# A change to a kernel

A Trainium2 kernel in raw Bass. Each change is traced through the code before it is run; then its result is given, and at the end why.

## The inputs

From the reference program:

~~~python
D_MODEL = 1024
BATCH = 1
SEQ = 256
DEPTH = 2
DEC_BATCH = 8
DEC_SEQ = 4
PAST_LEN = 256
PAGE_SIZE = 128
HEAD_DIM = 64
H_A = 8
H_B = 8
MIX_W_EVEN = (H_A + H_B) * HEAD_DIM
DIL_PATTERNS = ((128, 1), (512, 4), (2048, 16))
WINDOW_MAX = 2048
DIL_Q_BLOCK = 64
SB_Q_BLOCK = 128
SB_BIAS_INIT = -6.0
H_C = 4
DK_C = 128
DV_C = 128
H_D = 16
P_D = 64
N_D = 64
G_D = 4
D_INNER_D = H_D * P_D
CONV_W = 4
CONV_DIM = D_INNER_D + 2 * G_D * N_D
MIX_W_ODD = H_C * DV_C + D_INNER_D
IN_W_ODD = 2 * H_C * DK_C + 2 * H_C * DV_C + D_INNER_D + CONV_DIM + H_D
CHUNK = 64
D_FF = 2816
N_EXPERTS = 8
TOP_K = 2
D_FF_E = 3584
N_EVEN = (DEPTH + 1) // 2
N_ODD = DEPTH // 2
EPS = 1e-6
kernel_name = 'hybrid_dilated_stickbreak_hgrn2_mamba2_step'
~~~

The reference program's inputs, by name, type and shape:

~~~text
x_prompt: float32 [1, 256, 1024]
x_sample: float32 [8, 4, 1024]
cache_win_k: float32 [8, 1, 256, 8, 64]
cache_win_v: float32 [8, 1, 256, 8, 64]
cache_sb_k: float32 [20, 1, 128, 8, 64]
cache_sb_v: float32 [20, 1, 128, 8, 64]
page_table: int32 [8, 2]
state_hgrn: float32 [8, 1, 4, 128, 128]
state_ssm: float32 [8, 1, 16, 64, 64]
state_conv: float32 [8, 1, 3, 1536]
norm_mix_even: float32 [1, 1024]
w_in_even: float32 [1, 1024, 3072]
w_out_even: float32 [1, 1024, 1024]
sb_bias: float32 [1, 8]
norm_ffn_even: float32 [1, 1024]
w1_ffn: float32 [1, 1024, 2816]
w3_ffn: float32 [1, 1024, 2816]
w2_ffn: float32 [1, 2816, 1024]
norm_mix_odd: float32 [1, 1024]
w_in_odd: float32 [1, 1024, 4624]
hgrn_lb_logits: float32 [2, 512]
hgrn_gain: float32 [1, 512]
conv_w: float32 [1, 4, 1536]
conv_b: float32 [1, 1536]
dt_bias: float32 [1, 16]
a_log: float32 [1, 16]
d_skip: float32 [1, 16]
ssm_gain: float32 [1, 1024]
w_out_odd: float32 [1, 1536, 1024]
norm_ffn_odd: float32 [1, 1024]
w_router: float32 [1, 1024, 8]
we1: float32 [1, 8, 1024, 3584]
we3: float32 [1, 8, 1024, 3584]
we2: float32 [1, 8, 3584, 1024]
norm_final: float32 [1024]
~~~

## The kernel

This version passes the check below. Parts that the changes do not touch are left out, as marked.

~~~python
# ... lines 1 to 4 stand in the diff
F32 = mybir.dt.float32
F32R = mybir.dt.float32r
I32 = mybir.dt.int32
ALU = mybir.AluOpType
ACT = mybir.ActivationFunctionType
AX = mybir.AxisListType.X
P = 128
D = 1024
DC = D // P
TP = 256
NB, NT = 8, 4
TS = NB * NT
T = TP + TS
TILES = ((0, P), (P, P), (TP, TS))
# ... lines 19 to 26 left out
HM = 16
NE = 8
FE = 3584
FEC = FE // P
EPS = 1e-6
# ... lines 32 to 35 left out
CAP = 96
GROUP = 32
# ... lines 38 to 44 left out
FIRST_DOWNS = 4
DOWN_SLOTS = 7
IN_ODD_BLOCKS = (6, 7, 8, 9, 1, 0, 3, 4, 5, 2)
DIL_PATTERNS = ((128, 1), (512, 4), (2048, 16))
VEC = {"norm_mix_even": 0, "norm_ffn_even": 8, "norm_mix_odd": 16, "norm_ffn_odd": 24, "norm_final": 32,
# ... lines 50 to 66 left out
    within = p % GROUP - GROUP
# ... lines 68 to 96 left out
    core = {k: np.asarray(v, np.float32) for k, v in c.items()}
# ... lines 98 to 131 left out
    at, out = 0, {}
# ... lines 133 to 136 left out
class Count:
    def __init__(self, sem):
        self.sem, self.total, self.base = sem, 0, 0
    def up(self, by=1):
        self.total += by
        return self.sem, by
    def at(self, n):
        assert self.base + n > 0
        return self.sem, self.base + n
    def all(self):
        return self.sem, self.total
class Kernel:
    def __init__(self, nc, ctx, ins, outs, core, attn):
        self.nc, self.ins, self.outs = nc, ins, outs
        self.ctx = ctx
# ... lines 152 to 154 left out
        self.ps = ctx.enter_context(nc.psum_tensor("ps", [P, 8, 512], F32))
        self.residual = self.sb(ctx, "residual", [P, DC, T])
        self.act = self.sb(ctx, "act", [P, DC, T])
        self.core = self.sb(ctx, "core", [P, self.core_n])
# ... lines 159 to 162 left out
    def sb(self, ctx, name, shape, dt=F32, **side):
        return ctx.enter_context(self.nc.sbuf_tensor(name, shape, dt, **side))
# ... lines 165 to 175 left out
    def count(self, name):
# ... lines 177 to 186 stand in the diff
    def const(self, name):
        a, b = self.core_at[name]
        return self.core[:, a:b]
# ... lines 190 to 192 left out
    def weight_blocks(self):
        i = self.ins
        cols = lambda w, a, n: (w[0].rearrange("(k p) n -> p k n", p=P)[:, :, a:a + n], "cols", n)
        rows = lambda w, a, n: (w[0].rearrange("(k p) n -> p k n", p=P)[:, a:a + n, :], "rows", n)
# ... lines 197 to 211 left out
    def stream(self, sp, upto):
        for n in range(self.issued, min(upto, len(self.blocks))):
            src, how, width = self.blocks[n]
# ... lines 215 to 218 left out
            if how == "pair":
                for w, name in enumerate(("w1_ffn", "w3_ffn")):
                    part = self.ins[name][0].rearrange("(k p) n -> p k n", p=P)[:, :, 256 * src:256 * src + 256]
# ... lines 222 to 229 left out
    def __init__(self, k, gain, parts, rstd, lead=0):
        self.k, self.parts, self.rstd, self.first, self.lead = k, parts, rstd, VEC[gain], lead
        self.rounded, self.rest = k.count("x_rounded"), k.count("x_rest")
        self.squared, self.folded, self.summed = k.count("squared"), k.count("sq"), k.count("sum")
# ... lines 234 to 245 left out
    def square(self, act):
        for n in range(2):
            at = slice(4 * n, 4 * n + 4)
            act.activation(self.k.act[:, at, :], self.k.residual[:, at, :], ACT.Square).then_inc(*self.squared.up())
# ... lines 250 to 302 left out
        at = slice(2 * n, 2 * n + 2)
# ... lines 304 to 309 left out
class GroupNorm:
    def __init__(self, k, x, rs):
        self.k, self.x, self.rs, self.scaled = k, x, rs, k.count("out")
        self.root = k.count("root")
    def roots(self, act, banks):
        for n, bank in enumerate(banks):
            act.activation(self.rs[:, 2 + n, :], self.k.ps[:, bank, 0:T], ACT.Ln, scale=1.0 / 256, bias=EPS).then_inc(*self.root.up())
        for n in range(2):
            act.wait_ge(*self.root.at(n + 1))
            act.activation(self.rs[:, 2 + n, :], self.rs[:, 2 + n, :], ACT.Exp, scale=-0.5).then_inc(*self.root.up())
    def scale(self, dve, j):
        y = self.x[:, j, :]
        if j == 4:
            dve.wait_ge(*self.root.at(4))
        dve.scalar_tensor_tensor(y, y, self.k.vec[:, 52 + j:53 + j], self.rs[:, j // 2, :], ALU.mult, ALU.mult).then_inc(*self.scaled.up())
class Split:
# ... lines 326 to 336 left out
        for h, (n, _, _, _) in enumerate(self.halves):
# ... lines 338 to 352 left out
    def round_hi(self, act, h):
        if h >= len(self.halves):
            return
        n, first, raw, _ = self.halves[h]
# ... lines 357 to 367 left out
    def products(self, pe, out, h, cols, rows, x, first, last, source=None, lo_at=None):
# ... lines 369 to 381 left out
class RouterHead:
    def __init__(self, k, work, early_up):
        self.k, self.early_up = k, early_up
        flat = k.act[:, :, :].rearrange("p c t -> p (c t)")
        self.rows = [flat[:, 0:D], flat[:, D:2 * D]]
        self.wr = flat[:, 2 * D:2 * D + 64].rearrange("p (c e) -> p c e", c=DC)
        self.lg = flat[:, 2 * D + 64:2 * D + 88].rearrange("p (i e) -> p i e", i=3)
        self.chosen = flat[:, 2 * D + 88:2 * D + 112].rearrange("p (i e) -> p i e", i=3)
# ... lines 390 to 397 stand in the diff
        self.wr_in, self.weighted, self.scored, self.turned, self.added, self.step = (k.count(n) for n in (
            "late_in", "weighted", "scored", "turned", "residual_added", "dve_step"))
    def turned_at(self, i, u):
        return self.k.ps[0:TILES[i][1], 1 + 3 * u + i, :]
    def load(self, sp):
        k = self.k
        sp.dma_start(self.wr, k.ins["w_router"][0].rearrange("(c p) e -> p c e", p=P)).then_inc(*self.wr_in.up(16))
        sp.dma_start(self.gain, k.ins["norm_ffn_odd"][0].unsqueeze(0).broadcast_to([P, D])).then_inc(*self.gains_in.up(16))
        sp.dma_start(self.last_gain, k.ins["norm_final"].unsqueeze(0).broadcast_to([P, D])).then_inc(*self.gains_in.up(16))
        for q in range(4):
            src = k.ins["norm_ffn_odd"][0].rearrange("(c q r) -> q c r", q=4, r=GROUP)[q:q + 1]
            sp.dma_start(self.gain_of_quarter[GROUP * q:GROUP * q + GROUP, :].rearrange("p (c r) -> p c r", c=DC), src.broadcast_to([GROUP, DC, GROUP]))\
# ... lines 410 to 420 stand in the diff
        k = self.k
# ... lines 422 to 432 stand in the diff
        for i, (a, n) in enumerate(TILES):
# ... lines 434 to 443 stand in the diff
            self.turn(pe, 0)
            self.turn(pe, 1)
# ... lines 446 to 471 stand in the diff
        k, lg, gt, eq, chosen = self.k, self.lg, self.gt, self.eq, self.chosen
        def then(ins):
# ... lines 474 to 482 stand in the diff
        then(dve.tensor_tensor(eq[:, :, :, :], other, mine, ALU.is_equal))
        earlier = k.const("earlier_expert").rearrange("p (e f) -> p e f", e=NE).unsqueeze(1).broadcast_to([P, 3, NE, NE])
        then(dve.tensor_tensor(eq[:, :, :, :], eq[:, :, :, :], earlier, ALU.mult))
# ... lines 486 to 493 stand in the diff
    last = len(halves) - 1
    with ExitStack() as s:
# ... lines 496 to 498 left out
        piece = lambda buf, p: buf[:, :, D // PIECES * p:D // PIECES * p + D // PIECES]
        if source:
# ... lines 501 to 507 stand in the diff
                if source:
                    source.store_states(sp)
# ... lines 510 to 515 stand in the diff
                    if h or not norm:
                        sp_.await_hi(pe, h)
                    for m in range(DC):
# ... lines 519 to 525 left out
                        if hidden and h == 0 and m == 2 * ((total - 1) % 4):
                            pe.wait_ge(*hidden.scaled.at(2))
                        if hidden and h == last and m == 0:
                            pe.wait_ge(*hidden.rest.at(1))
# ... lines 530 to 536 left out
            def _(act):
                for h in range(len(halves)):
                    if source and h >= source.made:
                        act.wait_ge(*source.room)
                        act.wait_ge(*norm.scaled.at(2 * (h - source.made) + 2))
                        source.round_pair(act, h)
                    if norm and h == 0:
                        norm.roots(act, source.sum_banks)
                        for p in range(EARLY_PIECES, PIECES):
                            act.copy(piece(sp_.view(sp_.hi, 0), p), piece(halves[0][2], p)).then_inc(*sp_.hi_done.up())
                    elif h >= sp_.made:
                        sp_.round_hi(act, h)
                    if hidden and h == 1:
# ... lines 550 to 557 stand in the diff
                        act.wait_ge(*added.at(m + 1))
                        late.round_chunk(act, m, k.residual[:, m, :])
            @block.vector
            def _(dve):
# ... lines 562 to 582 left out
                for m in range(DC):
                    dve.wait_ge(*half_done.at(last + m + 1))
                    dve.tensor_tensor(k.residual[:, m, :], k.residual[:, m, :], k.ps[:, m, 0:T],
# ... lines 586 to 594 stand in the diff
    return eng.copy(out, in_) if eng.engine == mybir.EngineType.Activation else eng.tensor_copy(out, in_)
def stage_load_qkv(k, qkv, keys, bias, bias8, pages):
# ... lines 597 to 601 left out
    with ExitStack() as s:
        tok = k.sb(s, "tok", [P, 3, D])
        rows = k.sb(s, "rows", [P, P])
        parts = parts_of(k, s, "_qkv", DC)
        rstd = k.sb(s, "rstd_qkv", [P, T])
        const_in, vec_in, x_in, x_late, second_in = (k.count(n) for n in ("const_in", "vec_in", "x_in", "rows_in", "late_in"))
        turned, copied, vec_ready = k.count("turned"), k.count("copied"), k.count("first_ready")
# ... lines 609 to 611 left out
        norm = LateNorm(k, "norm_mix_even", parts, rstd)
        with k.stage() as block:
            sp_.start()
            @block.sync
            def _(sp):
                prompt = ins["x_prompt"][0].rearrange("(t p) d -> p t d", p=P)
                first = ins["w_in_even"][0].rearrange("(k p) n -> p k n", p=P)
# ... lines 619 to 636 left out
                def turn(c):
                    if c >= 6:
                        pe.wait_ge(*copied.at(c - 5))
                        pe.wait_ge(*norm.rest.at(c - 5))
                    for i, (a, n) in enumerate(TILES):
                        mm = pe.transpose(k.ps[:, bank_of(c), a:a + n], tok[0:n, i, P * c:P * c + P], ident[0:n, 0:n])
                    mm.then_inc(*turned.up())
# ... lines 644 to 711 left out
                def keep(c):
                    dve.wait_ge(*norm.rounded.at(c + 1))
                    dve.tensor_copy(k.residual[:, c, :], k.ps[:, bank_of(c), 0:T]).then_inc(*copied.up())
# ... lines 715 to 742 left out
def stage_attention(k, qkv, v_tokens, k_tokens, keys, soft0, prob, x, own, bias, bias8, pages):
# ... lines 744 to 746 left out
    W_S = PAST + TS
# ... lines 748 to 764 left out
        scored, taken, z_ready, exped, shifted, weighed, turned, copied, mixed, out = (k.count(n) for n in (
            "scored", "scores_taken", "z_ready", "exped", "shifted", "weighed", "turned", "copied", "mixed", "mixed_out"))
        copied_late, scaled, summed = k.count("copied_odd"), k.count("scaled"), k.count("summed")
        placed, keys_turned, scored_s, z_ready_s, exped_s, shifted_s, weighed_s, turned_s, copied_s, mixed_s, masked_s, collected_s, out_s = (k.count(n) for n in (
            "placed", "keys_turned", "scored_s", "z_ready_s", "exped_s", "shifted_s", "weighed_s", "turned_s", "copied_s", "mixed_s",
            "masked_s", "collected_s", "out_s"))
        keys_copied = (k.count("keys_copied_act"), k.count("keys_copied_dve"))
        keys_in = [k.count(f"keys_in{b}") for b in range(4)]
        vals_in, pages_in, bias_in, biased, zeroed = (k.count(n) for n in ("vals_in", "pages_in", "bias_in", "row_bias", "zeroed"))
        act_step, dve_step, v_stored = k.count("act_step"), k.count("dve_step"), k.count("stored")
# ... lines 775 to 845 left out
                def turn(i):
                    if i == 0:
                        pe.wait_ge(*weighed.at(1))
                        for eng in range(2):
                            pe.wait_ge(*kv_copied[eng].at(6))
                    if i >= 1:
                        pe.wait_ge(*copied.at(i))
                    if i >= 3:
                        pe.wait_ge(*copied_late.at(sum(steps[n][1] for n in range(i))))
                    if i >= 1:
                        pe.wait_ge(*weighed.at(i + 1))
                    for kt in range(steps[i][1] + 1):
                        for j in range(4):
                            mm = pe.transpose(k.ps[:, 2 + kt, P * j:P * j + P], prob[:, i % 2, j, P * kt:P * kt + P], ident)
                    mm.then_inc(*turned.up())
# ... lines 861 to 999 left out
                def then(ins, sig=dve_step):
                    ins.then_inc(*sig.up())
                    dve.wait_ge(*sig.all())
# ... lines 1003 to 1184 left out
                def then(ins, sig=act_step):
                    ins.then_inc(*sig.up())
                    act.wait_ge(*sig.all())
# ... lines 1188 to 1336 left out
    done, added = k.count("product_done"), k.count("residual_added")
# ... lines 1338 to 1377 left out
    norm.lead = -LAST
class Hidden:
    def __init__(self, k, s, parts, norm):
        self.k, self.parts, self.norm = k, parts, norm
        self.pair = [k.sb(s, f"hidden_pair{n}", [P, 2, T]) for n in range(2)]
        self.done, self.scaled, self.gated, self.made = (k.count(n) for n in ("pair_done", "scaled", "gated", "hidden_made"))
        self.rounded, self.rest, self.before = k.count("rounded"), k.count("rest"), 0
# ... lines 1385 to 1403 left out
    def take(self, dve, m):
        dve.wait_ge(*self.rounded.at(self.nth(m)))
        dve.tensor_tensor(self.parts[1][:, m, :], self.pair[m % 2][:, 1, :], self.parts[0][:, m, :].bitcast(F32), ALU.subtract)\
           .then_inc(*self.rest.up())
def stage_ffn_up(k, norm, weights, hidden):
    first, SUM = 8, 7
# ... lines 1410 to 1470 left out
    hidden.before = FC - 1
Q, F_, V, G, Z, X, DT = 0, 4, 8, 12, 16, 24, 36
# ... lines 1473 to 1476 left out
    first = 25
    done, out = k.count("product_done"), (k.count("even_out"), k.count("odd_out"))
    dt_block, halves, x, rstd, SUM, HELD = IN_ODD_BLOCKS.index(9), in_odd_halves(k), norm.parts, norm.rstd, 6, -norm.lead
# ... lines 1480 to 1485 left out
    lb_max, lb_exp, sigmoids, scaled = (k.count(n) for n in ("lb_max", "lb_exp", "sigmoids", "scaled"))
    old, decay, last = dta["old"], dta["decay"], dta["last"]
    par_in, raw_ready, log_ready, a_ready, dt_done, sums, ended, diffed = (k.count("d_" + n) for n in (
        "par_in", "raw", "log", "a", "dt", "sums", "ended", "diff"))
    act_step, dve_step = k.count("act_step"), k.count("dve_step")
    acum, wend = dta["acum"], dta["wend"]
    f, keep = proj[:, F_:F_ + 4, :], hg["k"]
# ... lines 1493 to 1573 left out
                def then(ins):
                    ins.then_inc(*act_step.up())
                    act.wait_ge(*act_step.all())
# ... lines 1577 to 1633 left out
                def then(ins, sig=dve_step):
                    ins.then_inc(*sig.up())
                    dve.wait_ge(*sig.all())
# ... lines 1637 to 1730 left out
def stage_hgrn(k, proj, hg, mixed_out, dt, dta, par):
    q, v, gate = proj[:, Q:Q + 4, :], proj[:, V:V + 4, :], proj[:, G:G + 4, :]
    k0, q0, decay = hg["k"], hg["q"], dta["decay"]
    dtt, at_s, last = dta["tok"], dta["tok_s"], dta["last"]
# ... lines 1735 to 1738 left out
    dve_step = k.count("dve_step")
    with ExitStack() as s:
# ... lines 1741 to 1788 left out
        SIDE, SUM = (6, 7, 4, 2, 6, 7, 6, 7), (3, 5, 4)
# ... lines 1790 to 1822 left out
                def then(ins, sig=dve_step):
                    ins.then_inc(*sig.up())
                    dve.wait_ge(*sig.all())
# ... lines 1826 to 1911 left out
                def square(n):
                    dst = (prompt_of(sq)[:, 0:512], prompt_of(sq)[:, 512:1024], sample_of(sq))[n]
                    act.wait_ge(*n_["y_dot"].at(n + 1))
                    act.activation(dst, k.ps[:, n, 0:dst.shape[1]], ACT.Square, scale=P ** -0.5).then_inc(*n_["sq"].up())
# ... lines 1916 to 2139 left out
    rows = dta["rows_dram"].ap()[4 * n:4 * n + 4, :].unsqueeze(0).broadcast_to([P, 4, TP])
# ... lines 2141 to 2143 left out
    dtt, at_s, rows, rows_s, ebc = (dta[x] for x in ("tok", "tok_s", "rows", "rows_s", "ebc"))
    first_out = 4
    dve_step = k.count("dve_step")
# ... lines 2147 to 2338 left out
                def then(ins, sig=dve_step):
                    ins.then_inc(*sig.up())
                    dve.wait_ge(*sig.all())
                def score(j):
                    m = dec[j % 4]
                    dve.wait_ge(*n_["exp"].at(j + 1))
                    dve.tensor_tensor(m[:, :, :], m[:, :, :], gm[:, j // 2, :].unsqueeze(1).broadcast_to([P, 2, 384]), ALU.mult)\
                       .then_inc(*n_["scores"].up())
                def take(j):
                    y = mixed_out[:, first_out + j, 0:TP]
                    dve.wait_ge(*n_["y_dot"].at(j + 1))
                    dve.tensor_tensor(y, k.ps[:, 5 + j % 2, 0:TP], proj[:, Z + j, 0:TP], ALU.mult).then_inc(*n_["y_taken"].up())
# ... lines 2351 to 2371 left out
                dve.tensor_tensor(by_skip[:, :, :], k.const("ident").unsqueeze(1).broadcast_to([P, 8, P]),
                                  dta["skip"][:, :].unsqueeze(2).broadcast_to([P, 8, P]), ALU.mult).then_inc(*skip_made.up())
# ... lines 2374 to 2438 left out
                dve.tensor_tensor(mixed_out[:, first_out:first_out + 8, TP:T], ys[:, :, :], proj[:, Z:Z + 8, TP:T], ALU.mult).then_inc(*n_["scaled"].up())
# ... lines 2440 to 2469 left out
                def square(j):
                    act.wait_ge(*n_["y_taken"].at(j + 1))
                    act.activation(dta["sq"][:, j, 0:TP], mixed_out[:, first_out + j, 0:TP], ACT.Square).then_inc(*n_["sq"].up())
# ... lines 2473 to 2526 left out
        source.made, source.room = 2, dta["statep_stored"]
        source.sum_banks = SUM_BANKS[2:]
# ... lines 2529 to 2535 left out
def load_up(k, sp, moe, e, b):
    n, which, c = b // 16, ("we1", "we3")[b // 8 % 2], b % 8
    sp.dma_start(moe["up_ring"][:, c, :], up_block(k, e, n, which, c)).then_inc(k.count(f"up_loaded{c}").sem, 16)
def load_down(k, sp, moe, e, r):
    at = r % DOWN_SLOTS
    dst = moe["down_ring"][:, at, :].rearrange("p (a d) -> p a d", a=2)
    sp.dma_start(dst, down_block(k, e, r)).then_inc(k.count(f"down_loaded{at}").sem, 16)
def gather(k, pool, moe, at):
    xn = moe["xn_dram"].ap().rearrange("t (q n) -> (t q) n", q=4)
# ... lines 2545 to 2551 stand in the diff
    I = ITEMS
    raw, table, pick = (moe[x] for x in ("raw", "table", "pick"))
    lg, chosen, sums = head.lg, head.chosen, head.sums
    with ExitStack() as s:
# ... lines 2556 to 2562 left out
        rows = [head.rows[0], head.rows[1], tail[:, :]]
        first = [tok[0:n, i, :] for i, (_, n) in enumerate(TILES)]
        slots = k.sb(s, "slots", [P, CAP])
        at_first = k.sb(s, "at_first", [P, 3, CAP])
        rstd = k.sb(s, "rstd_tokens", [P, 3])
# ... lines 2568 to 2594 left out
            "down_used", "xg_ready", "pick_ready", "item_gathered", "y_copied", "y_stored"))
        up_loaded = [k.count(f"up_loaded{c}").sem for c in range(UP_SLOTS)]
# ... lines 2597 to 2607 stand in the diff
            n = TILES[i][1]
# ... lines 2609 to 2615 stand in the diff
                def free_up(i, b):
                    sp.wait_ge(up_used, i * UP + (b - UP_SLOTS + 2))
# ... lines 2618 to 2627 left out
                def starts_of_next(i, e, blocks):
                    for b in blocks:
                        free_up(i, UP + b)
                        load_up(k, sp, moe, e, b)
                def expert(i):
# ... lines 2633 to 2642 stand in the diff
                sp.wait_ge(*tabled.at(1))
# ... lines 2644 to 2647 left out
                last = n_before_last(sp)
# ... lines 2649 to 2671 left out
            def _(pool):
# ... lines 2673 to 2678 left out
                last = n_before_last(pool)
                with pool.Fori(0, last) as i:
                    turn, taken = pool.compute_val(i + 1), pool.compute_val(i + 2)
# ... lines 2682 to 2695 left out
            def _(pe):
                def open_item():
                    pe.wait_ge(silu_done, 1)
                    for g in range(3):
# ... lines 2700 to 2704 left out
                        for c in range(2):
                            pe.wait_ge(up_loaded[c], 16)
                            block_of = head.early_up[:, UP_COLS * c:UP_COLS * c + UP_COLS].rearrange("p (q n) -> p q n", q=4)
                            for q in range(4):
                                mm = pe.matmul(k.ps[32 * q:32 * q + 32, g, 0:FW], xg[:, c, g, :], block_of[:, q, :],
                                               start=c == 0, stop=False, skip_group_check=True)
                            if g == 2:
# ... lines 2712 to 2718 stand in the diff
                        open_item()
# ... lines 2720 to 2750 left out
                def find():
# ... lines 2752 to 2756 left out
                    mm.then_inc(*found.up())
# ... lines 2758 to 2762 left out
                def combine():
                    pe.wait_ge(*own_made.at(6))
                    pe.wait_ge(y_copied, last + 1)
                    pe.wait_ge(item_taken, last + 2)
                    for i, (a, n) in enumerate(TILES):
                        if i == 2:
                            pe.wait_ge(*added.at(7))
                        for g in range(3):
                            for q in range(4):
# ... lines 2772 to 2788 stand in the diff
                            mm = pe.matmul(out, at_first[0:n, i, GROUP * g:GROUP * g + GROUP], by_quarter[:, q, :, :],
                                           start=i == 0, stop=i == 2, skip_group_check=True)
                    mm.then_inc(*found.up())
# ... lines 2792 to 2795 left out
                last = n_before_last(pe)
# ... lines 2797 to 2801 left out
            def _(dve):
# ... lines 2803 to 2806 left out
                def then(ins, sig=dve_step):
                    ins.then_inc(*sig.up())
# ... lines 2809 to 2824 stand in the diff
                    ins = dve.transpose(xg[:, :, g, :], raw[:, g, :].rearrange("p (j r) -> p j r", r=GROUP))
                    if g < 2:
                        ins.then_inc(*half_x.up())
                    else:
                        dve.wait_ge(*half_x.at(3))
# ... lines 2830 to 2836 stand in the diff
                then(dve.scalar_tensor_tensor(rank[:, :, :], cum[:, 0:NE].unsqueeze(1).broadcast_to([P, 3, NE]), float(CAP), rank[:, :, :], ALU.mult, ALU.add))
                dve.scalar_tensor_tensor(spot[:, 0, :, :], rank[:, :, :], -FAR, chosen[:, :, :], ALU.add, ALU.mult).then_inc(*dve_step.up())
                then(dve.scalar_tensor_tensor(spot[:, 1, :, :], rank[:, :, :], 1.0, chosen[:, :, :], ALU.add, ALU.mult))
                dve.tensor_reduce(home[:, 0, :], spot[:, 0, :, :], AX, ALU.min).then_inc(*dve_step.up())
# ... lines 2841 to 2846 left out
                dve.tensor_tensor(at_slot[:, :, :, :], n_past[:, :, :].unsqueeze(3).broadcast_to([P, 2, 3, P]), slot, ALU.is_equal)\
                   .then_inc(*dve_step.up())
# ... lines 2849 to 2905 left out
                last = n_before_last(dve)
# ... lines 2907 to 2912 left out
                for j, (_, n) in enumerate(TILES):
                    if j == 0:
                        dve.wait_ge(*vals_in.at(48))
                    dve.scalar_tensor_tensor(rows[j], first[j], moe["gate"][0:n, 0, j:j + 1], rows[j], ALU.mult, ALU.add)\
                       .then_inc(*added.up())
                dve.wait_ge(*added.at(3))
                dve.wait_ge(*rows_in.at(48))
                for j, (_, n) in enumerate(TILES):
                    dve.scalar_tensor_tensor(rows[j], second[j], moe["gate"][0:n, 1, j:j + 1], rows[j], ALU.mult, ALU.add)\
                       .then_inc(*added.up())
                dve.wait_ge(*added.at(6))
                def add_last(j):
                    n = TILES[j][1]
                    by_quarter = rows[j].rearrange("p (q n) -> p q n", q=4)
                    dve.wait_ge(*combined.at(j + 1))
                    dve.tensor_tensor(by_quarter, k.ps[0:n, 4 * (j % 2):4 * (j % 2) + 4, 0:256], by_quarter, ALU.add).then_inc(*added.up())
                def mean(j):
                    n = TILES[j][1]
                    dve.wait_ge(*squared.at(j + 1))
                    dve.tensor_scalar(stat[0:n, j, 0:1], stat[0:n, j, 0:1], 1.0 / D, EPS, ALU.mult, ALU.add).then_inc(*ready.up())
                def scale(j):
                    n = TILES[j][1]
                    dve.wait_ge(*rooted.at(2 * j + 2))
# ... lines 2936 to 2944 left out
                scale(1)
# ... lines 2946 to 2958 stand in the diff
                    act.wait_ge(*xn_made.at(4 * i + 4))
                    act.dma_start(moe["xn_dram"].ap()[a:a + n, :], tok[0:n, i, :]).then_inc(*stored.up(16))
# ... lines 2961 to 2969 left out
                def copy_y(i):
                    act.wait_ge(down_used, i * DOWN + (DOWN + DOWN_SLOTS))
                    act.copy(y[:, 0:2, :], k.ps[:, 6, :].rearrange("p (g d) -> p g d", g=2)).then_inc(y_copied, 1)
                    act.copy(y[:, 2, :], k.ps[:, 7, 0:256]).then_inc(item_taken, 1)
                last = n_before_last(act)
# ... lines 2975 to 2981 left out
                def square(j):
                    n = TILES[j][1]
                    act.wait_ge(*added.at(6 + j + 1))
                    act.activation(first[j], rows[j], ACT.Square, accum_out=stat[0:n, j, 0:1]).then_inc(*squared.up())
# ... lines 2986 to 2997 left out
def program(nc, ins, outs, core, attn):
    with ExitStack() as ctx:
        k = Kernel(nc, ctx, ins, outs, core, attn)
        with ExitStack() as early:
# ... lines 3002 to 3039 left out
            with ExitStack() as s:
# ... lines 3041 to 3047 left out
                dta = {"acum": acum, "wend": wend, "tok": k.sb(s, "dt_tokens", [P, 2, 48]),
                       "skip": k.sb(s, "skip", [P, 8]), "sq": k.act, "tok_s": k.sb(s, "dt_samples", [P, 3, 2, 2]), "rows_in": [],
                       "rows_dram": nc.dram_tensor("decay_rows", [HM, TP], F32), "rows_s_dram": nc.dram_tensor("decay_rows_s", [HM, TS], F32)}
# ... lines 3051 to 3058 left out
                dta["rows"] = k.sb(s, "decay_rows_all", [P, 2, 4, TP])
# ... lines 3060 to 3066 left out
                mixed_out = k.sb(s, "mixed_out", [P, 12, T])
                stage_hgrn(k, proj, hg, mixed_out, dt, dta, par)
                turned.close()
                with ExitStack() as c:
                    parts = parts_of(k, c, "_hgrn_out", 4)
                    source = SplitInput(k, mixed_out, 12, *([p] for p in parts))
                    with ExitStack() as t:
                        weights = weight_parts(k, t, "_out_odd")
                    source.first_hi = weights[0][0][:, :].rearrange("p (a b) -> p a b", a=2)
# ... lines 3076 to 3089 stand in the diff
        'hgrn_gain', 'conv_w', 'conv_b', 'dt_bias', 'a_log', 'd_skip', 'ssm_gain', 'w_out_odd',
        'norm_ffn_odd', 'w_router', 'we1', 'we3', 'we2', 'norm_final']
# ... lines 3092 to 3094 left out
def kernel(**inputs):
# ... lines 3096 to 3100 left out
    core, attn = shape_constants()
# ... lines 3102 to 3109 left out
    for i, shape in enumerate(_OUTS):
        outs.append(nc.dram_tensor(f"out_{i}_dram", shape, F32, kind="ExternalOutput").ap())
# ... lines 3112 to 3114 left out
~~~

## The check

Each version is built for the chip and then run in the instruction-level simulator with its race detector on. The run must end, and the outputs must be finite and agree with the reference within bounds. A version can fail by a data race, a semaphore race, a deadlock, NaN or inf, wrong values, a read of memory that it has not written, or a refusal by the build. The simulator fills memory that was never written with NaN and refuses most reads of bytes that still belong to an earlier tile.

## Change 1, to the kernel above

~~~diff
--- before.py
+++ after.py
@@ -1,4 +1,4 @@
-from contextlib import ExitStack
+from contextlib import ExitStack, nullcontext
 import concourse.bass as bass
 import numpy as np
 from concourse import mybir
@@ -177,10 +177,10 @@
         if name not in self.counts:
             self.counts[name] = Count(self.ctx.enter_context(self.nc.semaphore(name)))
         return self.counts[name]
-    def stage(self, **how):
+    def stage(self, within=None):
         for c in self.counts.values():
             c.base = c.total
-        return self.nc.Block(**how)
+        return nullcontext(within) if within else self.nc.Block()
     def warm(self, pe, bank, times):
         for _ in range(times):
             pe.matmul(self.ps[:, bank, 0:T], self.const("ident"), self.ones_wide[:, :], start=True, stop=True)
@@ -390,8 +390,10 @@
         self.sums = flat[:, 2 * D + 112:2 * D + 118].rearrange("p (u i) -> p u i", u=2)
         self.gt, self.eq = (work[:, 192 * n:192 * n + 192].rearrange("p (i e f) -> p i e f", i=3, e=NE) for n in range(2))
         self.junk = [work[:, n:n + 512] for n in (512, 1024, 1536)]
-        self.squared, self.kept = k.count("squared"), k.count("copied")
-        self.gain, self.gains_in = k.const("head_pair"), k.count("x_in")
+        self.turned_here = []
+        self.part = work[0:NE, 0:T]
+        self.squared, self.gain, self.gains_in = k.count("squared"), k.const("head_pair"), k.count("x_in")
+        self.part_scored, self.part_kept, self.kept, self.chose = (k.count(x) for x in ("scored_s", "copied_s", "keys_copied_dve", "weighed_s"))
         at = k.core_at["ssd_past"][0]
         self.last_gain = k.core[:, at:at + D]
         self.gain_of_quarter = k.core[:, at + D:at + D + 256]
@@ -410,11 +412,12 @@
               .then_inc(*self.gains_in.up(16))
         for c in range(EARLY_UP):
             sp.dma_start(self.early_up[:, UP_COLS * c:UP_COLS * c + UP_COLS], up_block(k, slice(0, 1), 0, "we1", c)).then_inc(k.count(f"up_loaded{c}").sem, 16)
-        sp.wait_ge(*self.gains_in.at(96))
+        self.gains_here = self.gains_in.at(96)
     def weigh(self, dve):
         gain = self.k.vec[:, VEC["norm_ffn_odd"]:VEC["norm_ffn_odd"] + DC].unsqueeze(2).broadcast_to([P, DC, NE])
         dve.memset(self.sums, 0.0).then_inc(*self.step.up())
         dve.memset(self.lg, 0.0).then_inc(*self.step.up())
+        self.sums_clear = self.step.all()
         dve.wait_ge(*self.wr_in.at(16))
         dve.tensor_tensor(self.wr, self.wr, gain, ALU.mult).then_inc(*self.weighted.up())
     def score(self, pe, c):
@@ -422,11 +425,20 @@
         if c == 0:
             pe.wait_ge(*self.weighted.at(1))
         pe.wait_ge(*self.added.at(c + 1))
+        mm = pe.matmul(k.ps[0:NE, 0, 0:T], self.wr[:, c, :], k.residual[:, c, :], start=c == 0, stop=c == DC - 2)
+        if c == DC - 2:
+            mm.then_inc(*self.part_scored.up())
+            self.part_here = self.part_scored.all()
+    def finish_scores(self, pe):
+        k = self.k
+        pe.wait_ge(*self.part_kept.at(1))
+        pe.wait_ge(*self.added.at(DC))
         for i, (a, n) in enumerate(TILES):
-            mm = pe.matmul(k.ps[0:n, 0, NE * i:NE * i + NE], k.residual[:, c, a:a + n], self.wr[:, c, :],
-                           start=c == 0 and i == 0, stop=c == DC - 1, skip_group_check=True)
-        if c == DC - 1:
-            mm.then_inc(*self.scored.up())
+            out = k.ps[0:n, 0, T + NE * i:T + NE * i + NE]
+            pe.matmul(out, self.part[:, a:a + n], k.const("ident")[0:NE, 0:NE], start=i == 0, stop=False, skip_group_check=True)
+            mm = pe.matmul(out, k.residual[:, DC - 1, a:a + n], self.wr[:, DC - 1, :], start=False, stop=True, skip_group_check=True)
+        mm.then_inc(*self.scored.up())
+        self.scores_here = self.scored.all()
     def turn(self, pe, c):
         k = self.k
         pe.wait_ge(*self.added.at(max(c, 3 if c < 4 else 6) + 1))
@@ -434,10 +446,13 @@
             mm = pe.transpose(self.turned_at(i, c // 4)[:, P * (c % 4):P * (c % 4) + P], k.residual[:, c, a:a + n], k.const("ident"))
         if c % 4 == 3:
             mm.then_inc(*self.turned.up())
+            self.turned_here.append(self.turned.all())
     def follow(self, pe, m):
-        if m == 4:
+        if m == 2:
             self.score(pe, 0)
+        elif m == 3:
             self.score(pe, 1)
+        elif m == 4:
             self.score(pe, 2)
         elif m == 5:
             self.score(pe, 3)
@@ -446,26 +461,28 @@
         elif m == 6:
             self.score(pe, 4)
             self.turn(pe, 2)
+            self.turn(pe, 3)
+        elif m == 7:
             self.score(pe, 5)
-        elif m == 7:
-            self.turn(pe, 3)
             self.score(pe, 6)
-            self.score(pe, 7)
-            for c in range(4, DC):
+            for c in range(4, DC - 1):
                 self.turn(pe, c)
-            self.k.warm(pe, 7, 2)
-    def take(self, act):
-        act.wait_ge(*self.step.at(1))
-        for nth, (i, u) in enumerate(((2, 0), (0, 0), (1, 0), (0, 1), (1, 1), (2, 1))):
-            n = TILES[i][1]
-            act.wait_ge(*self.turned.at(u + 1))
-            if u == 0 and i < 2:
-                act.wait_ge(*self.kept.at(i + 1))
-            if nth >= 3:
-                act.wait_ge(*self.squared.at(nth - 2))
-            act.activation(self.junk[nth % 3][0:n, :], self.turned_at(i, u), ACT.Square, accum_out=self.sums[0:n, u, i:i + 1]).then_inc(*self.squared.up())
+            self.finish_scores(pe)
+            self.turn(pe, DC - 1)
+            self.k.warm(pe, 7, 5)
+    def square(self, act, u):
+        if u == 0:
+            act.wait_ge(*self.sums_clear)
+        for i, (_, n) in enumerate(TILES):
+            act.wait_ge(*self.turned_here[u])
+            if u:
+                act.wait_ge(*self.squared.at(i + 1))
+            act.activation(self.junk[i][0:n, :], self.turned_at(i, u), ACT.Square, accum_out=self.sums[0:n, u, i:i + 1]).then_inc(*self.squared.up())
+    def keep_part(self, dve):
+        dve.wait_ge(*self.part_here)
+        dve.tensor_copy(self.part, self.k.ps[0:NE, 0, 0:T]).then_inc(*self.part_kept.up())
     def keep(self, dve):
-        dve.wait_ge(*self.turned.at(1))
+        dve.wait_ge(*self.turned_here[0])
         for i in range(2):
             dve.tensor_copy(self.rows[i][:, 0:512], self.turned_at(i, 0)).then_inc(*self.kept.up())
     def choose(self, dve):
@@ -474,9 +491,9 @@
             ins.then_inc(*self.step.up())
             dve.wait_ge(*self.step.all())
         dve.wait_ge(*self.step.all())
-        dve.wait_ge(*self.scored.at(1))
-        dve.tensor_copy(lg[0:TS, 2, :], k.ps[0:TS, 0, 16:24]).then_inc(*self.step.up())
-        then(dve.tensor_copy(lg[:, 0:2, :], k.ps[:, 0, 0:16].rearrange("p (i e) -> p i e", i=2)))
+        dve.wait_ge(*self.scores_here)
+        dve.tensor_copy(lg[0:TS, 2, :], k.ps[0:TS, 0, T + 16:T + 24]).then_inc(*self.step.up())
+        then(dve.tensor_copy(lg[:, 0:2, :], k.ps[:, 0, T:T + 16].rearrange("p (i e) -> p i e", i=2)))
         other = lg[:, :, :].unsqueeze(2).broadcast_to([P, 3, NE, NE])
         mine = lg[:, :, :].unsqueeze(3).broadcast_to([P, 3, NE, NE])
         dve.tensor_tensor(gt[:, :, :, :], other, mine, ALU.is_gt).then_inc(*self.step.up())
@@ -486,8 +503,8 @@
         then(dve.tensor_tensor(gt[:, :, :, :], gt[:, :, :, :], eq[:, :, :, :], ALU.add))
         then(dve.tensor_reduce(chosen[:, :, :], gt[:, :, :, :], AX, ALU.add))
         valid = k.const("valid").rearrange("p (i e) -> p i e", i=3)
-        then(dve.scalar_tensor_tensor(chosen[:, :, :], chosen[:, :, :], 2.0, valid, ALU.is_lt, ALU.mult))
-def gemm_rows(k, tag, first, total, x, source=None, norm=None, head=None, weights=None, hidden=None, late=None):
+        dve.scalar_tensor_tensor(chosen[:, :, :], chosen[:, :, :], 2.0, valid, ALU.is_lt, ALU.mult).then_inc(*self.chose.up())
+def gemm_rows(k, tag, first, total, x, source=None, norm=None, head=None, weights=None, hidden=None, late=None, within=None):
     half_done, added = k.count("row_half_done"), k.count("residual_added")
     nblocks, PIECES = -(-total // 4), 4
     halves = row_halves(k, first, total)
@@ -501,7 +518,7 @@
             for part, rest_of_x in zip(source.parts, parts_of(k, s, tag, total - 2 * source.made)):
                 part.bufs.append(rest_of_x)
             x = source.parts
-        with k.stage() as block:
+        with k.stage(within) as block:
             sp_.start()
             @block.sync
             def _(sp):
@@ -510,6 +527,7 @@
                 k.stream(sp, first + nblocks + EARLY_SLOTS)
                 if head:
                     head.load(sp)
+                    head.all_read = half_done.at(last + DC)
             @block.tensor
             def _(pe):
                 for h in range(len(halves)):
@@ -550,8 +568,6 @@
                         hidden.gate(act, total - 1)
                         hidden.round(act, total - 1)
                         act.preload_act_table_set(LOG_EXP)
-                if head:
-                    head.take(act)
                 if late:
                     sp_.round_hi(act, last + 1)
                     for m in range(in_time):
@@ -586,9 +602,6 @@
                                       ALU.add).then_inc(*added.up())
                     if late and 1 <= m <= in_time:
                         late.take_chunk(dve, m - 1, k.residual[:, m - 1, :])
-                if head:
-                    head.keep(dve)
-                    head.choose(dve)
         if late:
             late.lead = -in_time
 def copy(eng, out, in_):
@@ -2545,7 +2558,7 @@
     for g in range(3):
         pool.indirect_dma_start(moe["raw"][:, g, :], None, xn, bass.IndirectOffsetOnAxis(at[:, g:g + 1], 0))\
             .then_inc(k.count("item_gathered").sem, 16)
-def stage_experts(k, moe, head):
+def stage_experts(k, moe, head, within):
     UP, DOWN = 32, 14
     JN = UP_COLS // P
     FW = UP_COLS // 4
@@ -2597,11 +2610,11 @@
         down_loaded = [k.count(f"down_loaded{c}").sem for c in range(DOWN_SLOTS)]
         vals_in, rows_in, added, squared, ready, rooted, done, stored = (k.count(x) for x in (
             "vals_in", "rows_in", "residual_added", "squared", "mean", "root", "normed", "stored"))
-        summed, copied, averaged, inverted, exp_in, exped, ranked, counted, slotted, found = (k.count(x) for x in (
-            "summed", "copied", "scaled", "weighed", "diff", "exped", "ranked", "past_placed", "slotted", "found"))
+        copied, averaged, inverted, exp_in, exped, ranked, counted, slotted, found = (k.count(x) for x in (
+            "copied", "scaled", "weighed", "diff", "exped", "ranked", "past_placed", "slotted", "found"))
         half_x, tabled, xn_made, dve_step = (k.count(x) for x in ("placed", "taps", "tokens_copied", "dve_step"))
         cleared, zeros_in, diagonal, spread, own_made, combined = (k.count(x) for x in (
-            "zeroed", "kv_stored", "turned_s", "mixed_s", "masked_s", "mixed"))
+            "zeroed", "keys_in0", "turned_s", "mixed_s", "masked_s", "mixed"))
         def n_before_last(eng):
             return eng.value_load(table[0:1, ITEMS + 1:ITEMS + 2], min_val=NE - 1, max_val=MAX_ITEMS - 1)
         def homes_of(i):
@@ -2609,7 +2622,8 @@
             at = k.ps[:, 6, 256 * i:256 * i + 256] if i < 2 else k.ps[:, 7, 512 - 2 * TS:512]
             return at.rearrange("p (u t) -> p u t", u=2)
         both_of = k.ps[:, 6, :].rearrange("p (i u t) -> p u i t", i=2, u=2)
-        with k.stage() as block:
+        ranks = k.ps[:, 7, T:T + 24].rearrange("p (i e) -> p i e", i=3)
+        with k.stage(within) as block:
             xn_in = stored.at(48)
             @block.sync
             def _(sp):
@@ -2633,10 +2647,13 @@
                     return bass.ds(sp.value_load(table[0:1, bass.ds(i, 1)], min_val=0, max_val=NE - 1), 1)
                 late = range(DOWN_SLOTS, DOWN)
                 e = slice(0, 1)
+                sp.wait_ge(*head.all_read)
+                for r in range(FIRST_DOWNS):
+                    load_down(k, sp, moe, e, r)
+                sp.wait_ge(*head.chose.at(1))
+                sp.wait_ge(*head.squared.at(6))
                 for b in range(EARLY_UP, UP_SLOTS):
                     load_up(k, sp, moe, e, b)
-                for r in range(FIRST_DOWNS):
-                    load_down(k, sp, moe, e, r)
                 ups(0, e, range(UP_SLOTS, UP))
                 for r in range(FIRST_DOWNS, DOWN_SLOTS):
                     load_down(k, sp, moe, e, r)
@@ -2712,7 +2729,7 @@
                                 mm.then_inc(up_used, 1)
                 def count():
                     for i in range(3):
-                        mm = pe.matmul(k.ps[:, 7, 32:32 + NE], k.const("ones"), chosen[:, i, :], start=i == 0, stop=i == 2)
+                        mm = pe.matmul(k.ps[:, 7, T + 32:T + 32 + NE], k.const("ones"), chosen[:, i, :], start=i == 0, stop=i == 2)
                     mm.then_inc(*counted.up())
                 def item(i, opening=False):
                     if opening:
@@ -2772,17 +2789,16 @@
                                 mm = pe.matmul(k.ps[0:n, 4 * (i % 2) + q, 0:256], own[32 * q:32 * q + 32, g, a:a + n], y[32 * q:32 * q + 32, g, :],
                                                start=g == 0, stop=g == 2)
                         mm.then_inc(*combined.up())
-                for i in range(3):
-                    for e in range(i + 1):
-                        mm = pe.matmul(k.ps[:, 1, NE * i:NE * i + NE], k.const("ones") if e < i else k.const("before"), chosen[:, e, :],
-                                       start=e == 0, stop=e == i)
-                mm.then_inc(*ranked.up())
-                k.warm(pe, 2, 2)
+                pe.wait_ge(*head.chose.at(1))
+                pe.matmul(ranks[:, :, :], k.const("before"), chosen[:, :, :], start=True, stop=False, skip_group_check=True)
+                pe.matmul(ranks[:, 1:3, :], k.const("ones"), chosen[:, 0:1, :].broadcast_to([P, 2, NE]), start=False, stop=False, skip_group_check=True)
+                pe.matmul(ranks[:, 2, :], k.const("ones"), chosen[:, 1, :], start=False, stop=True, skip_group_check=True).then_inc(*ranked.up())
+                k.warm(pe, 7, 2)
                 pe.wait_ge(*slotted.at(3))
                 for g in range(3):
                     for i, (_, n) in enumerate(TILES):
-                        if g == 0 and i != 1:
-                            pe.wait_ge(*copied.at(3 + i // 2))
+                        if g == 0:
+                            pe.wait_ge(*(head.kept.at(3), copied.at(2), copied.at(3))[i])
                         by_quarter = rows[i][0:n, :].rearrange("p (c q r) -> p q c r", c=DC, q=4)
                         for q in range(4):
                             out = k.ps[32 * q:32 * q + 32, (0, 2, 3)[g], 0:256].rearrange("p (c r) -> p c r", c=DC)
@@ -2809,16 +2825,22 @@
                     dve.wait_ge(*sig.all())
                 dve.memset(cum[:, 0:1], 0.0).then_inc(*dve_step.up())
                 ones = k.ones_wide[:, 0:CAP]
-                then(dve.tensor_tensor_scan(slots[:, :], ones, ones, 0.0, ALU.mult, ALU.add))
+                dve.tensor_tensor_scan(slots[:, :], ones, ones, 0.0, ALU.mult, ALU.add).then_inc(*dve_step.up())
+                head.keep_part(dve)
+                head.keep(dve)
+                head.choose(dve)
+                dve.wait_ge(*head.squared.at(6))
                 then(dve.tensor_tensor(rstd[:, :], sums[:, 0, :], sums[:, 1, :], ALU.add))
-                then(dve.tensor_scalar(rstd[:, :], rstd[:, :], 1.0 / D, EPS, ALU.mult, ALU.add), averaged)
+                dve.tensor_scalar(rstd[:, :], rstd[:, :], 1.0 / D, EPS, ALU.mult, ALU.add).then_inc(*averaged.up())
+                dve.wait_ge(*head.turned_here[1])
+                dve.tensor_copy(rows[0][:, 512:D], head.turned_at(0, 1)).then_inc(*head.kept.up())
                 dve.wait_ge(*ranked.at(1))
-                ranks = k.ps[:, 1, 0:24].rearrange("p (i e) -> p i e", i=3)
                 then(dve.scalar_tensor_tensor(spot0[:, :], ranks[:, :, 0], 1.0, chosen[:, :, 0], ALU.add, ALU.mult))
                 dve.wait_ge(*inverted.at(2))
                 for i in range(3):
                     dve.tensor_scalar(at_first[:, i, :], slots[:, :], spot0[:, i:i + 1], rstd[:, i:i + 1], ALU.is_equal, ALU.mult)                       .then_inc(*slotted.up())
                 dve.tensor_copy(rank[:, :, :], ranks).then_inc(*half_x.up())
+                dve.wait_ge(*head.gains_here)
                 for g in range(3):
                     dve.wait_ge(*found.at(g + 1))
                     then(dve.tensor_tensor(raw[:, g, :], k.ps[:, (0, 2, 3)[g], 0:256], head.gain_of_quarter, ALU.mult))
@@ -2830,7 +2852,7 @@
                         ins.then_inc(xg_ready, 1)
                 dve.memset(y[:, :, :], 0.0).then_inc(*cleared.up())
                 dve.wait_ge(*counted.at(1))
-                count = k.ps[:, 7, 32:32 + NE]
+                count = k.ps[:, 7, T + 32:T + 32 + NE]
                 then(dve.tensor_scalar(cnt[:, :], count, float(CAP), 1.0, ALU.is_gt, ALU.add))
                 then(dve.scalar_tensor_tensor(cnt[:, :], count, 2.0 * CAP, cnt[:, :], ALU.is_gt, ALU.add))
                 then(dve.tensor_tensor_scan(cum[:, 1:NE + 1], k.ones_wide[:, 0:NE], cnt[:, :], 0.0, ALU.mult, ALU.add))
@@ -2946,13 +2968,15 @@
                 scale(2)
             @block.scalar
             def _(act):
+                head.square(act, 0)
                 act.copy(tail[:, 0:512], head.turned_at(2, 0)).then_inc(*copied.up())
+                head.square(act, 1)
+                act.copy(rows[1][:, 512:D], head.turned_at(1, 1)).then_inc(*copied.up())
                 act.wait_ge(*averaged.at(1))
                 act.activation(rstd[:, :], rstd[:, :], ACT.Ln).then_inc(*inverted.up())
                 act.wait_ge(*inverted.at(1))
                 act.activation(rstd[:, :], rstd[:, :], ACT.Exp, scale=-0.5).then_inc(*inverted.up())
-                for i in range(3):
-                    act.copy(rows[i][:, 512:D], head.turned_at(i, 1)).then_inc(*copied.up())
+                act.copy(rows[2][:, 512:D], head.turned_at(2, 1)).then_inc(*copied.up())
                 act.wait_ge(*exp_in.at(1))
                 act.activation(gate[:, :, :], gate[:, :, :], ACT.Exp).then_inc(*exped.up())
                 for i, (a, n) in enumerate(TILES):
@@ -3076,14 +3100,15 @@
                     stage_ssd(k, proj, xc, dta, mixed_out, source)
                     k.sb(c, "room_for_weights", [P, 2 * SLOT])
                     head = RouterHead(k, dta["rows"][:, :, :, :].rearrange("p a b t -> p (a b t)"), flat)
-                    gemm_rows(k, "_out_odd", 35, 12, None, source, GroupNorm(k, mixed_out[:, 4:12, :], k.act[:, 0:4, :]), head, weights)
+                    last_block = ctx.enter_context(k.stage())
+                    gemm_rows(k, "_out_odd", 35, 12, None, source, GroupNorm(k, mixed_out[:, 4:12, :], k.act[:, 0:4, :]), head, weights, within=last_block)
         with ExitStack() as s:
             moe = {"raw": k.sb(s, "item_raw", [P, 3, 256]),
                    "pick": k.sb(s, "item_pick", [P, GROUPS], I32),
                    "pick_now": k.sb(s, "item_pick_now", [P, 3], I32), "home": k.sb(s, "item_home", [P, GROUPS], I32), "home_now": k.sb(s, "item_home_now", [P, 3], I32),
                    "gate": k.sb(s, "token_gate", [P, 2, 3]), "table": k.sb(s, "item_table", [1, ITEMS + 2], I32),
                    "xn_dram": nc.dram_tensor("xn_rows", [T, D], F32), "y_dram": nc.dram_tensor("y_rows", [2 * T + CAP, D], F32)}
-            stage_experts(k, moe, head)
+            stage_experts(k, moe, head, last_block)
 _INS = ['x_prompt', 'x_sample', 'cache_win_k', 'cache_win_v', 'cache_sb_k', 'cache_sb_v', 'page_table',
         'state_hgrn', 'state_ssm', 'state_conv', 'norm_mix_even', 'w_in_even', 'w_out_even', 'sb_bias',
         'norm_ffn_even', 'w1_ffn', 'w3_ffn', 'w2_ffn', 'norm_mix_odd', 'w_in_odd', 'hgrn_lb_logits',
~~~

### Trace

1. Hunks in order.
 - `nullcontext` is imported. `stage(within)` still sets `c.base = c.total`, but can return an already open block, so `gemm_rows` and `stage_experts` share one block with no barrier between.
 - RouterHead: `kept` moves from "copied" to "keys_copied_dve". New names are `part_scored`, `part_kept` and `chose`; `squared` stays "squared". `part` is `work[0:8, 0:T]`.
 - `load` no longer waits for the gains. `sums_clear` is saved.
 - `score` is transposed into bank 0, columns 0 to 287. `finish_scores` writes logits at T to T+23 of bank 0.
 - `follow` is reordered. `take` becomes `square`; `keep_part` is new; `choose` reads at T.
 - `gemm_rows` drops `take`, `keep` and `choose`, and `head.all_read` is added.
 - Experts: `zeros_in` is renamed, ranks move to bank 7 at T, counts to T+32, the warm-up goes from bank 2 to bank 7, loads get waits, and DVE and ACT openings take the head's work.
 - `program` opens `last_block` on `ctx`.

2. Bases. Does the second `stage` call break the head's waits? `part_kept` gets no increment in `gemm_rows`, so `part_kept.at(1)` has the same value in both calls. Values crossing the boundary, such as `part_here`, `turned_here`, `scores_here`, `sums_clear` and `all_read`, are saved as absolute tuples. `added` gets its eight increments in `gemm_rows`, and experts' `added.at(3)` then counts from there. These hold if bodies are traced at their decorators, which the saved tuples presuppose.

3. Scores. For c = 0 to 6, `score` accumulates wr_c (K=128, 8 columns) against residual c (288 columns) in bank 0; start at 0, stop at 6. `score(0)` waits `added.at(1)`, so the add that reads bank 0 is finished. At c = 6 the increment fires, DVE copies to `part`, and `part_kept` rises to 1.
 `finish_scores` then transposes `part` through the 8x8 identity and adds chunk 7. Three tiles give T+0, T+8, T+16, ending at 312, inside 512. The start on i = 0 clears the bank's bits over all four quadrants, and later tiles overwrite clear columns before adding. The arithmetic is complete.

4. Could `finish_scores` and DVE wait on each other? PE reaches it at m = 7 and needs `added.at(8)` plus `part_kept`. DVE makes its eight adds, the memset and scan, then `keep_part`, which needs only c = 6. Provided `follow(7)` comes after the product of m = 7 is signalled (that call is left out), no cycle appears.

5. Banks 1 to 6. `turned_at(i,u)` is bank 1+3u+i. For u = 0 the turns follow adds 0 to 3; for u = 1 they wait at least `added.at(7)`, and bank 6 belongs to chunk 6. `turned_here[1]` is signalled by c = 7 after `finish_scores`. PE later writes banks 0, 2, 3 in `find`, after `kept.at(3)`, `copied.at(2)`, `copied.at(3)`. DVE's third `kept` follows `keep` and `choose`; ACT's copies follow its squares. The old readers are covered. However, DVE and ACT can both read bank 1 or 2: `head.keep` copies `turned_at(0,0)` and `turned_at(1,0)`, while `head.square(act, 0)` reads the same banks after the same `turned_here[0]`. The former order (`act.wait_ge(*self.kept.at(i + 1))`) was deleted with `take`. Is another order printed? `square` waits only `sums_clear` and `turned_here[0]`; `keep` waits only `turned_here[0]` and sits behind `keep_part`, which `finish_scores` needs. `turned_here[0]` comes from c = 3 at m = 6, earlier than DVE's last add, so ACT usually starts first, yet nothing orders the two. The Trainium skill's PSUM page says a ScalarE read with a VectorE read on one bank and quadrant collides.

6. The ranks. PE issues three matmuls into `ranks` = `k.ps[:, 7, T:T + 24]`, the last raising `ranked`, then at once `k.warm(pe, 7, 2)`. `warm` writes `self.ps[:, bank, 0:T]`, so bank 7, columns 0 to 287, all partitions. DVE waits `ranked.at(1)` and then reads `ranks[:, :, 0]`, and later copies `ranks`, from bank 7. Does PE wait for that reader before warming? The next PE wait, `slotted.at(3)`, comes after the warm calls. Columns are disjoint, but the same PSUM page says two engines in one bank and quadrant collide whatever the columns. Before, ranks were in bank 1 and the warm-up in bank 2. This is an unordered pair of PE write and DVE read.
 The warm matmuls' `start=True` clears bits but no data, so the ranks' values themselves survive.

7. Values of the ranks. `before` on all three tiles, `ones` with tile 0 added to tiles 1 and 2, `ones` with tile 1 added to tile 2: the same sums as the old nested loop. Counts at T+32 to T+39 are 320 to 327, below the sample homes at 448.

8. The shared name "squared". `head.squared` and experts' `squared` are both `k.count("squared")`. The six head squares now fall after the experts' base. Later ACT does `square(j)` with `accum_out=stat[0:n, j, 0:1]` and `squared.up()`, and these bring base+7, +8, +9. DVE's `mean(j)` still does `dve.wait_ge(*squared.at(j + 1))`, that is base+1, +2, +3. The head has already reached base+6, so the wait holds nothing back. Does another wait order it? `square(0)` waits `added.at(7)`, raised by `add_last(0)`; `mean` needs only DVE's own order plus that dead wait. `combined` comes from PE, which waits on `added.at(7)`, not on any square. So DVE reads and rewrites `stat` in place while ACT writes it, unordered, on every schedule.

9. Memory lifetimes. `work` is `dta["rows"]`, whose stack closes before experts allocate, and it is now used by `gt`, `eq`, `junk` and `part` inside experts. SP waits `head.chose.at(1)` and `head.squared.at(6)` before the up ring's later slots, and `all_read` before the down ring. Which tensors land on `work` is left out, so nothing is concluded. DVE's opening memset and scan follow its last add, hence all `gemm_rows` products.

10. Gains. The removed SP wait is replaced by `dve.wait_ge(*head.gains_here)` before `gain_of_quarter`. `last_gain` is read later on DVE. This closes.

11. Weighing. Three unordered pairs stand: ACT and DVE reading banks 1 and 2; the warm-up in bank 7 beside the ranks' reader; and `mean` beside `square` on `stat`. The bank pairs come first in time; the `stat` pair is certain on every schedule. If the detector overlooked banks, `stat` would still be reported, or wrong or unwritten statistics would follow. The forecast is a data race.

Verdict before the run: it fails with a data race (chance of passing: 4 in 100).

### Result

The version failed with a data race.

~~~text
PsumBankConflict: PSUM bank conflict (core 0): DVE READ(ps) and the earlier Activation READ(ps) both use PSUM bank 1, partitions 0-31, and nothing orders them: the earlier instruction is Activation instruction #464 and engine DVE is only synchronized with Activation instructions through #463.
Prior Instruction I-15619 : ACT Activation wait:S[turned]>=17 out=[dt.float32@decay_rows_all_set+512:[[2048, 128], [1, 512]], dt.float32@act_set+2160:[[2304, 128], [1, 1]]] in=[dt.float32@ps_set+512:[[4096, 128], [1, 512]], 0, 1, 0] func=ActivationFunctionType.Square  update:S[squared]++1
Current Instruction I-15365 : DVE TensorCopy wait:S[turned]>=17 out=[dt.float32@act_set:[[2304, 128], [1, 512]]] in=[dt.float32@ps_set+512:[[4096, 128], [1, 512]]]  update:S[keys_copied_dve]++1
  F
~~~

## Trying a fix

Step 5 found it: `square` (Activation #464, I-15619) and `keep` (DVE, I-15365) read bank 1 behind one `turned>=17`; DVE is synchronized only through #463. DVE must wait for each square. Steps 6 and 8 name two further slips; `count` shares step 6's bank 7.

~~~diff
--- before.py
+++ after.py
@@ -485,4 +485,5 @@
         dve.wait_ge(*self.turned_here[0])
         for i in range(2):
+            dve.wait_ge(*self.squared.at(i + 1))
             dve.tensor_copy(self.rows[i][:, 0:512], self.turned_at(i, 0)).then_inc(*self.kept.up())
     def choose(self, dve):
@@ -2729,4 +2730,5 @@
                                 mm.then_inc(up_used, 1)
                 def count():
+                    pe.wait_ge(*half_x.at(1))
                     for i in range(3):
                         mm = pe.matmul(k.ps[:, 7, T + 32:T + 32 + NE], k.const("ones"), chosen[:, i, :], start=i == 0, stop=i == 2)
@@ -2794,5 +2796,5 @@
                 pe.matmul(ranks[:, 1:3, :], k.const("ones"), chosen[:, 0:1, :].broadcast_to([P, 2, NE]), start=False, stop=False, skip_group_check=True)
                 pe.matmul(ranks[:, 2, :], k.const("ones"), chosen[:, 1, :], start=False, stop=True, skip_group_check=True).then_inc(*ranked.up())
-                k.warm(pe, 7, 2)
+                k.warm(pe, 2, 2)
                 pe.wait_ge(*slotted.at(3))
                 for g in range(3):
@@ -2951,5 +2953,5 @@
                 def mean(j):
                     n = TILES[j][1]
-                    dve.wait_ge(*squared.at(j + 1))
+                    dve.wait_ge(*squared.at(6 + j + 1))
                     dve.tensor_scalar(stat[0:n, j, 0:1], stat[0:n, j, 0:1], 1.0 / D, EPS, ALU.mult, ALU.add).then_inc(*ready.up())
                 def scale(j):
~~~

Squares 1 and 2 need no DVE work after `keep`, so the new waits close no cycle. Once `chose` has risen, both readers of bank 2 are finished, so the warm-up is free there. `half_x.at(1)` holds `count` until the ranks are copied, and `mean` now skips the head's six squares. What remains is memory shared across the removed barrier, such as `tail` or rings placed over weights, whose placement is left out. Chance of passing: 66 in 100.

The patched version passed the check.

The run confirms that the patched version passes; it was not run on a chip. The patch cures the fault: each `keep` copy now waits for its square, so that overlap is given up. The warm-up moves back to bank 2, undoing one line of the change. No run tested the hunks alone. Where `count` is called is left out, so its wait guards an order that is not shown and may be more than needed.

## Why change 1 failed

The rule that decides is on the Trainium skill's PSUM page: two engines in one bank and quadrant collide, a ScalarE read with a VectorE read included. That page measured error 1004 and mostly wrong data for overlapping reads, so on a chip the data of both reads would be at risk whenever the two overlap. Before the change, `take` made ACT wait for DVE's copy of each shared bank.

The trace in hindsight. Step 5 decided it. One detail of step 5 is false, without weight for the verdict: the printed writes of banks 0, 2 and 3 stand in PE's opening loop after `slotted.at(3)`, not in `find`.

The failing run settles only the bank 1 pair; the bank 2 read has the same cause. The warm-up of step 6 and the `stat` pair of step 8 were not reached by that run. The patched version has neither: it warms bank 2, whose earlier readers now precede `head.chose`, and `mean` waits `squared.at(6 + j + 1)`, base+7 to base+9, matching the last three squares. Step 4 rested on the left-out call of `follow`, and step 9 left open which tensors land on `work`. Step 10 places the read of `last_gain` on DVE, but that read stands in left-out lines.

To carry over. When a removed routine held a wait between two engines' reads of one PSUM bank and quadrant, check that something in the new code still orders the two, in either direction, because two reads collide too. When work moves past the call that sets the bases, as the head's squares did here, recount every `at(n)` on a counter that the moved work raises.
